# A change to a kernel

A Trainium2 kernel in raw Bass. Each change is traced through the code before it is run; then its result is given, and at the end why.

## The inputs

From the reference program:

~~~python
D_MODEL = 1024
BATCH = 1
SEQ = 256
DEPTH = 2
GRID_W = 64
CTX_LEN = 256
N_MIXERS = 3
N_MOD = 9
D_FF = 2816
MACARON_W = 0.5
NORM_EPS = 1e-6
NEG_INF = -1e9
DA_HEADS = 8
DA_HEAD_DIM = 64
DA_Q_BLOCK = 128
ROPE_BASE = 10000.0
ROPE_PAIRS = DA_HEAD_DIM // 4
NA_HEADS = 16
NA_HEAD_DIM = D_MODEL // NA_HEADS
NA_ROWS = 8
NA_COLS = 16
RW_HEAD = 64
RW_HEADS = D_MODEL // RW_HEAD
RW_DECAY_LORA = 64
RW_AAA_LORA = 64
RW_GATE_LORA = 160
RW_LN_EPS = 64e-5
RMS_EPS = 1e-6
Q_BLOCK = 128
MLA_HEADS = 4
MLA_NOPE = 64
MLA_ROPE = 32
MLA_V = 64
MLA_Q_LORA = 256
MLA_KV_LORA = 128
MLA_WIDTH = MLA_HEADS * MLA_V
ROPE_THETA = 10000.0
GDN_HEADS = 4
GDN_DK = 128
GDN_DV = 128
GDN_CONV = 4
GDN_CHUNK = 64
GDN_WIDTH = GDN_HEADS * GDN_DV
MOBA_HEADS = 4
MOBA_DH = 64
MOBA_BLOCK = 256
MOBA_TOPK = 3
MOBA_WIDTH = MOBA_HEADS * MOBA_DH
T5_BUCKETS = 32
T5_MAX_DIST = 2048
MIX_WIDTH = MLA_WIDTH + GDN_WIDTH + MOBA_WIDTH
IN_COLS = sum(IN_SIZES)
_drawn_inputs = setup_inputs
def setup_inputs(seed=0):
    out = dict(first_inputs(seed))
    for name, value in second_inputs(seed + 1).items():
        if name != "x":
            out[name + "_2"] = value
    return out
def setup_inputs(seed=0):
    import zlib
    import numpy as np
    out = dict(_drawn_inputs(seed))
    spreads = {}
    factors = {'da_subln_g': 3.15,
     'na_rpb': 5.884,
     'norm_w_2': 6.126,
     'mla_q_norm_2': 8.0,
     'mla_kv_norm_2': 8.0,
     'gdn_norm_w_2': 8.0,
     't5_table_2': 3.663,
     'final_norm_w_2': 2.808}
    for name, (base, spread) in spreads.items():
        noise = np.random.default_rng([zlib.crc32(name.encode()), seed]).standard_normal(out[name].shape)
        drawn = base * np.exp(spread * noise) if base else spread * noise
        out[name] = __import__('jax').numpy.asarray(drawn.astype(out[name].dtype))
    for name, factor in factors.items():
        out[name] = (out[name] * factor).astype(out[name].dtype)
    return out
~~~

## The kernel

This version passes the check below. Parts that the changes do not touch are left out, as marked.

~~~python
from contextlib import ExitStack, contextmanager
import numpy as np
import concourse.bass as bass
from concourse import mybir
F32 = mybir.dt.float32
F32R = mybir.dt.float32r
ALU = mybir.AluOpType
ACT = mybir.ActivationFunctionType
AX = mybir.AxisListType
P = 128
D = 1024
DC = D // P
# ... lines 13 to 20 left out
SLOT = DC * 256
# ... lines 22 to 113 left out
    def up(self, k=1):
        self.n += k
        return self.now()
# ... lines 117 to 122 left out
    def take(self):
        bank = self.first + self.n % self.count
        free = self.n // self.count
        if self.turn is not None:
            free = self.turn + free
        return bank, self.up(), free
# ... lines 129 to 131 left out
        before = [t.n for t, _ in tallies]
# ... lines 133 to 144 left out
def build(nc, A, out, const, tab_dram, rows_dram):
    with ExitStack() as ctx:
        def sb(name, shape):
            return ctx.enter_context(nc.sbuf_tensor(name, shape, F32))
        def sem(name):
            return ctx.enter_context(nc.semaphore(name))
        banks = ctx.enter_context(nc.psum_tensor("banks", [P, 8, 512], F32))
        psum = [banks[:, b, :] for b in range(8)]
        hT = sb("hT", [P, DC, T])
        with nc.sbuf_tensor("scratch", [P, 2 * DC * T], F32) as scratch:
            pass
        uR = ctx.enter_context(nc.sbuf_tensor("uR", [P, 2, DC, T], F32R))
        with nc.sbuf_tensor("gR", [P, 2, F0, T], F32R) as gR:
# ... lines 158 to 161 left out
        wh = ctx.enter_context(nc.sbuf_tensor("wh", [P, 2, SLOT], F32R))
        wl = ctx.enter_context(nc.sbuf_tensor("wl", [P, 2, SLOT], F32R))
# ... lines 164 to 172 left out
        half = sb("half", [P, 2, T])
        rootR = ctx.enter_context(nc.sbuf_tensor("rootR", [P, 2, 2 * TT], F32R))
        identR = ctx.enter_context(nc.sbuf_tensor("identR", [P, P], F32R))
        with nc.sbuf_tensor("ada_buf", [P, 768 + DC * ADA_N], F32) as ada_buf:
# ... lines 177 to 182 left out
        negm = sb("negm", [P, 2, 2, 2])
# ... lines 184 to 252 left out
        qsq = half[:, :, :].rearrange("p a (b n) -> p (a b) n", n=SEQ)
# ... lines 254 to 278 left out
        w_hi = sem("w_hi")
        w_lo = sem("w_lo")
# ... lines 281 to 289 left out
        w_half = sem("w_half")
# ... lines 291 to 322 left out
        sc_full = sem("sc_full")
# ... lines 324 to 332 left out
        negm_ready = sem("negm_ready")
# ... lines 334 to 427 left out
        def steps(text):
            words = [word.split("@") for word in text.split()]
            return [((a.split(".")[0], *map(int, a.split(".")[1:])), [int(b) for b in "".join(rest)]) for a, *rest in words]
        HY_PE_BANKS = steps("""
            W.5.1 W.7.1 W.6.0 W.6.1 W.14.0 W.14.1 W.4.0 W.4.1 St.1@2 W.3.0 W.3.1 W.0.0 W.0.1 W.11.0
            Di.1.0@3 Di.1.1@4 St.0@5 Gt@2 W.1.0 KK.0@6 Di.0.0@7 Cb.1@2 Cu@3 Cb.0@4 Ms@5 T.4.0@7 Di.0.1@3 W.9.0
            W.9.1 Md.1@7 Md.0@4 KK.1@5 TL.0@2 Mv.1@6 Mk.0@7 TY.0@3 Mv.0@2 Mk.1@6 Mp@7 QK.0@3 QK.1@2 L.1.0@6 W.8.0
            W.8.1 TL.1@3 P.1.0@65 W.2.0 TY.1@2 Mq.0@4 L.2.0@7 W.2.1 P.2.0@32 L.1.1@5 T.8.0@6 T.8.1@4 Mr.0@7 P.1.1@52
            L.3.0@3 Mq.1@6 L.2.1@4 W.15.0 Mr.1@3 P.3.0@25 P.2.1@64 W.15.1 L.4.0@3 W.13.0 L.3.1@2 P.4.0@54 As.0@6
            As.1@7 As.2@3 P.3.1@24 L.5.0@5 At.0@6 As.3@7 L.4.1@5 At.1@2 P.5.0@46 P.4.1@35 At.2@7 Av.0@2 L.6.0@4
            Av.1@6 Av.2@7 At.3@2 P.6.0@4 L.5.1@3 Av.3@5 W.13.1 P.5.1@76 W.12.0 L.6.1@2 F.1@4 W.12.1 F.2@3 F.3@5
            As.4@6 P.6.1@7 W.10.0 F.4@2 As.5@4 F.5@3 As.6@5 At.4@7 F.6@6 Av.4@2 As.7@3 At.5@4 At.6@7 Fs@5 Av.5@2
            W.10.1 Av.6@6 At.7@4 Fd.0@5 Fd.1@3 O.0.0 Av.7@2 O.0.1 O.0.2 O.0.3 O.1.0 O.1.1 O.2.0 O.2.1 O.3.0
            O.3.1""")
        HY_PE = [tok for tok, _ in HY_PE_BANKS]
        HY_ACT = [tok for tok, _ in steps("""
            Ld.0 We.5 Ld.1 We.7 S.5 Ld.2 We.6 S.7 We.14 Ld.3 S.6 Ld.4 We.4 Ld.5 We.3 S.4 Ld.6 We.0 S.3 We.11 Ld.7 Gt Ge
            We.1 Ld.8 T.4.0 De.1 De.0 Eg We.9 Ld.9 Mv.1 Mk.0 TY.0 Mv.0 Mk.1 L.1.0 We.8 Ld.10 TY.1 Mq.0 L.2.0 S.8
            We.2 Ld.11 L.1.1 T.8.0 T.8.1 L.3.0 Mq.1 L.2.1 We.15 Ld.12 L.4.0 L.3.1 As.0 As.1 L.5.0 At.0 As.2 L.4.1
            As.3 At.1 At.2 L.6.0 At.3 L.5.1 We.13 Ld.13 L.6.1 F.1 We.12 Ld.14 F.2 F.3 As.4 F.5 As.5 At.4 As.6 F.6
            At.5 As.7 At.6 U.0 We.10 U.2 At.7 U.4 U.6 Ld.15 Ld.16 Sq.0 Ld.17 Sq.1 Ld.18 Sq.2 Sq.3
            Ld.19""")]
        HY_DVE = [tok for tok, _ in steps("""
            Re.0 C.5 Re.1 C.7 Re.2 C.6 Re.3 St.1 Re.4 Di.1.1 C.4 Re.5 C.3 Di.1.0 Re.6 Sc.1.0 Sc.1.1 St.0 Ga Re.7
            Di.0.0 Gb Di.0.1 Sc.0.0 Cu Cb.1 Cb.0 Ms Re.8 Md.1 Md.0 KK.0 Me.1 Sc.0.1 TL.0 Xa.0 Re.9 Lm.1.0 Xt.0 QK.0
# ... lines 453 to 459 stand in the diff
            return l * len(same) + same.index(tok) + 1
        def last(l, order, *toks):
            return max(count(l, order, *tok) for tok in toks)
        def hy_products():
            plan, uses, full = {}, [0] * 8, dict.fromkeys("wg", 0)
            def take(key, kind, taken, counted=1):
                full[kind] += counted
                plan[key] = (taken, [uses[b] for b in taken], full[kind])
                for b in taken:
                    uses[b] += 1
            for l in range(LAYERS):
                for tok, taken in HY_PE_BANKS:
                    if tok[0] == "W":
                        b = HY_BLOCKS.index(tok[1])
                        if b == 0:
                            take((l, "W", tok[1]), "w", [0, 1])
                            take((l, "W", HY_BLOCKS[1]), "w", [2])
                        elif tok[2] == 0:
                            take((l, "W", tok[1]), "w", [(b + 1) % 2])
                    elif tok[0] == "O":
                        if tok[1] == 0 and tok[2] == 0:
                            for j in range(2):
                                take((l, "O", 0, j), "w", [j], j)
                        elif tok[1] == 3:
                            take((l, *tok), "w", [(6, 3)[tok[2]]])
                        elif tok[1] and tok[2] == 0:
                            take((l, "O", tok[1]), "w", [1 + tok[1]])
# ... lines 487 to 491 left out
        HY_DIAGS = [tok for tok in HY_DVE if tok[0] in ("Di", "Md", "Fd")]
        HY_STATS = [tok for tok in HY_DVE if tok[0] in ("St", "Ms", "Fs")]
        def hy_diag(tok):
            a = {"Di": lambda g, p: (8 * g + 4 * p, 4), "Md": lambda p: (16 + 2 * p, 2), "Fd": lambda p: (24 + 4 * p, 4)}[tok[0]](*tok[1:])
            return (*a, diags[HY_DIAGS.index(tok) % 2])
# ... lines 497 to 520 left out
        def da_products():
            plan, uses, full, turn = {}, [0] * 8, 0, 0
            def take(key, bank=None, counted=1):
                nonlocal full, turn
                full += counted
                if bank is None:
                    bank = turn % 2
                    turn += 1
                plan[key] = (bank, uses[bank], full)
                uses[bank] += 1
            for n in range(-8, -5):
                take(("unit", n), 6 if n == -6 else n + 10)
            for n in DA_STEPS:
                g, i = da_unit(n)
                if i is not None and n >= -5:
                    take(("unit", n), n + 10 if n < -4 else None)
                if da_rot(n) is not None:
                    take(("rot", n), 6 + n % 2 if n < 0 else None)
                for what, after in (("stats", 3), ("spread", 4)):
                    h = da_head(n, after)
                    if h is not None:
                        take((what, h), after - 1 if h == 6 else after + 1 if h == 7 else None)
                if n in DA_TURNS:
                    take(("turn", n), None, 0)
                if n == DA_PIECE:
                    take(("ada", n), None, 0)
# ... lines 547 to 553 stand in the diff
            for m in range(-8, 24):
                bank = 6 if m == -6 else m + 10 if m < -4 else turn % 2
                turn += m >= -4
                full += 1
                plan["unit", m] = (bank, uses[bank], full)
                uses[bank] += 1
                if m == NA_TURN:
                    bank = turn % 2
                    turn += 1
                    plan["turn", m] = (bank, uses[bank], full)
                    uses[bank] += 1
            return plan, uses
        NG, NG_USES = na_products()
        SC0, TR0 = 32, 32
        def fill_parts(st, j):
            if st == "na":
                return [(ada_buf[:, 1280:4864].rearrange("p (k n) -> p k n", k=7), 0, 7),
                        (probn[:, 0:1, 0:ADA_N], 7, 8)]
            if j == 0:
                return [(adaw[ADA_HEAD - 1], 0, DC)]
            return [(scratch[:, 9 * T:16 * T].rearrange("p (k n) -> p k n", k=7), 0, 7),
                    (bigc[:, 10:11, 0:ADA_N], 7, 8)]
        def chunks_of(parts):
            return [dst[:, k - k0, :] for dst, k0, k1 in parts for k in range(k0, k1)]
        SIZES = []
# ... lines 579 to 589 left out
        def _(sp):
# ... lines 591 to 598 left out
            def block_in(s, pairs):
                b = nblk.now()
                if not isinstance(b, int) or b >= 2:
                    sp.wait_ge(w_lo, b - 1)
# ... lines 603 to 724 left out
        def _(pe):
            gemm, small, opsum = Banks(0, 4), Banks(4, 2), Banks(6, 2)
            tl = {k: Tally() for k in ("u", "g", "w", "sq", "sum", "diag", "qkv", "v", "probn", "probT", "bias", "on",
                                       "vh", "aa", "ada", "adat", "p", "sq2", "half")}
# ... lines 729 to 799 left out
            def head_together(os, u0):
                w = weights(0, DC, 256)
                late = [x[:, 1, 0:DC * 256].rearrange("p (k n) -> p k n", k=DC) for x in (wh, wl)]
# ... lines 803 to 805 left out
                for k in range(DC):
# ... lines 807 to 815 left out
                    if k == 3:
                        head_mul(3)
                        pe.wait_ge(w_half, tl["half"].up())
# ... lines 819 to 840 left out
            def postnorm(st, c0):
# ... lines 842 to 868 left out
                to, n = run[run.index(st) + 1], FILLS.get(st, 0)
# ... lines 870 to 894 left out
            def weights(s, kc, width):
                pe.wait_ge(w_lo, tl["w"].up())
                return [w[:, s, 0:kc * width].rearrange("p (k n) -> p k n", k=kc) for w in (wh, wl)]
            def by_halves():
                pe.wait_ge(w_half, tl["half"].up())
                return [x[:, 0, :].rearrange("p (k n) -> p k n", k=DC) for x in (wh, wl)], (w_lo, tl["w"].up())
            def first_weights():
                w = weights(0, DC, 256)
                pe.wait_ge(w_half, tl["half"].up())
                return [w, [x[:, 1, 0:DC * 256].rearrange("p (k n) -> p k n", k=DC) for x in (wh, wl)]]
# ... lines 905 to 923 left out
            def da_heads():
# ... lines 925 to 940 left out
                for n in DA_STEPS:
# ... lines 942 to 957 left out
                    if 0 <= m < len(items):
# ... lines 959 to 963 left out
                        for j in range(2):
                            ins = mm(banks[:, 2 + m % 2 * 2 + j, 0:nk], it["q"][j], it["k"][j], start=True, stop=True)
                        ins.then_inc(sc_full, 1)
# ... lines 967 to 1025 left out
            def na_heads():
# ... lines 1027 to 1043 left out
                for m in NA_STEPS:
# ... lines 1045 to 1065 left out
                    if j == 0 and 0 <= n - 1 < NA_N:
# ... lines 1067 to 1072 left out
                        pe.wait_ge(probT_ready, probT0 + 2 * n)
                        for kt in range(TT):
                            for h in range(2):
                                ins = mm(psum[7][64 * h:64 * h + 64, it["tile"] * P:it["tile"] * P + P], it["v"][h][kt],
                                         probT[:, h, kt, :], start=(kt == 0), stop=(kt == TT - 1))
                        ins.then_inc(pv_done, 1)
                    if j == 0 and 0 <= n + 2 < NA_N:
                        b, it = n % 2, items[n + 2]
                        pe.wait_ge(qkv_ready, qkv0 + (n + 2) // 4 * 4 + 3 + it["pair"] % 2)
                        pe.wait_ge(sc_free[b], SC0 // 2 + (n + 2) // 2)
                        pe.wait_ge(bias_ready, n + 3)
                        for h in range(2):
                            mm(banks[:, 2 + 2 * b + h, :], it["q"][h], it["k"][h], start=True, stop=False)
                        for h in range(2):
                            ins = mm(banks[:, 2 + 2 * b + h, CTX:T], flip, maskb[:, h, :], start=False, stop=True)
                        ins.then_inc(sc_full, 1)
                    if 0 <= n < NA_N:
                        if j == 0:
                            pe.wait_ge(probn_ready, probn0 + n + 1)
                        pe.wait_ge(tr_free, TR0 + m)
                        for kt in range(TT):
                            ins = nc.tensor.transpose(psum[6][:, kt * P:kt * P + P], prob[:, n % 2, j, kt * P:kt * P + P], ident)
                        ins.then_inc(tr_full, 1)
                    if m == NA_OUT:
                        for b in range(2):
# ... lines 1098 to 1105 stand in the diff
                                               both(u2, k, slice(CTX, T)), k == 0, k == DC - 1)
                            if k == DC - 1:
                                ins.then_inc(gemm_full, 1)
                tl["qkv"].up(16)
                tl["v"].up(16)
                tl["probn"].up(NA_N)
                tl["probT"].up(2 * NA_N)
            def hybrid(l):
                if l:
                    prenorm()
                tl["vh"].up()
                u0 = tl["u"].n
                tl["u"].up(DC + 4)
                items = list(hy_items())
                rows = l * 4
                w = {}
                def take(*key):
                    taken, uses, _ = HP[(l, *key)]
                    for b, n in zip(taken, uses):
                        if n:
                            pe.wait_ge(hb_free[b], n)
                    return psum[taken[0]]
                def four(o, pairs):
                    for h in range(GH):
                        parts = pairs(h)
# ... lines 1131 to 1137 left out
                for tok in HY_PE:
                    kind, *at_ = tok
                    if kind == "W":
                        n, j = at_
                        b = HY_BLOCKS.index(n)
# ... lines 1143 to 1196 left out
                    elif kind in ("Di", "Fd"):
                        _, _, d = hy_diag(tok)
                        pe.wait_ge(hd_ready, l * len(HY_DIAGS) + HY_DIAGS.index(tok) + 1)
# ... lines 1200 to 1277 left out
                    elif kind == "Fs":
# ... lines 1279 to 1285 left out
                    elif kind == "Ms":
                        pe.wait_ge(we_done, last(l, HY_ACT, ("We", 0), ("We", 1)))
                        o = take(*tok)
                        for t in range(2):
                            for k in range(2):
                                mm(o[:, t:t + 1], half[:, 0, k * SEQ + t * P:k * SEQ + t * P + P], ones[:, 0:1],
                                   start=(k == 0), stop=(k == 1))
                        for t in range(2):
                            ins = mm(o[:, 2 + t:3 + t], half[:, 1, t * P:t * P + P], ones[:, 0:1], start=True, stop=True)
                        ins.then_inc(hg_full, 1)
                    elif kind == "Md":
                        _, _, d = hy_diag(tok)
                        pe.wait_ge(hd_ready, l * len(HY_DIAGS) + HY_DIAGS.index(tok) + 1)
# ... lines 1299 to 1339 left out
                    elif kind == "As":
# ... lines 1341 to 1359 left out
                    elif kind == "At":
                        i = at_[0]
                        nt = items[i]["tile"] + 1
                        pe.wait_ge(hprob_ready, count(l, HY_DVE, "At", i))
# ... lines 1364 to 1368 left out
                    elif kind == "Av":
                        i = at_[0]
                        it, t = items[i], items[i]["tile"]
                        if i < 4:
                            pe.wait_ge(mv_ready, last(l, HY_ACT, *[("Mv", kt) for kt in range(t + 1)]))
                        else:
                            pe.wait_ge(we_done, count(l, HY_ACT, "We", 14))
                        pe.wait_ge(hprobT_ready, count(l, HY_ACT, "At", i))
                        o = take(*tok)
                        for kt in range(t + 1):
                            for j in range(2):
                                ins = mm(o[64 * j:64 * j + 64, 0:P], it["v"][j][kt], hprobT[:, i % 2, j, kt, :],
                                         start=(kt == 0), stop=(kt == t))
                        ins.then_inc(hg_full, 1)
                    elif kind == "O":
                        b, j = at_
                        cols = slice(j * P, j * P + P)
                        if b == 0:
                            if j == 0:
                                w["out"] = weights(0, DC, 256)
                                w["two"] = [take("O", 0, c_) for c_ in range(2)]
                            pe.wait_ge(u_ready, u0 + DC + count(0, HY_DVE, "V", 2 * j))
                            for k in (2 * j, 2 * j + 1):
                                for c_ in range(2):
                                    ins = product_step(w["two"][c_][:, 0:SEQ], both(w["out"], k, slice(c_ * P, c_ * P + P)),
                                                       both(u2, k, slice(CTX, T)), k == 0, k == DC - 1)
# ... lines 1395 to 1401 stand in the diff
                        if b == 3:
                            w["o"] = take(*tok)
                        a = j * SEQ if b < 3 else 0
                        ins = product3(w["o"][:, a:a + SEQ],
                                       [(both(w["out"], k, cols), both(u2, k, slice(CTX, T)), None) for k in range(DC)])
                        if j or b == 3:
                            ins.then_inc(hw_full, 1)
            tl["g"].up(2)
            pe.wait_ge(const_in, 16)
            pe.wait_ge(x_in, 32)
            for k in range(DC):
                if k == 4:
                    pe.wait_ge(vec_in, 16 * 12)
                    o = sbank()
                    for j, r in enumerate((128, 89, 72, 96)):
                        ins = nc.tensor.transpose(o[:, j * P:j * P + r], vraw[0:r, j, :], ident[0:r, 0:r])
                    ins.then_inc(small_full, 1)
                b, _, _ = gemm.take()
                if k >= 4:
                    pe.wait_ge(h_ready, k - 3)
                o = psum[b]
                for t in range(TT):
                    ins = nc.tensor.transpose(o[:, t * P:t * P + P], stage[:, t, k * P:k * P + P], ident)
                ins.then_inc(gemm_full, 1)
            own_stats()
# ... lines 1427 to 1514 left out
        def _(act):
            gemm, small = Banks(0, 4), Banks(4, 2)
            own = Tally()
            tl = {k: Tally() for k in ("h", "var", "n", "g", "gm", "sq", "negm", "probn", "pv", "o", "vh", "aa", "head",
                                       "yadd", "w0", "w1", "split", "ada", "p")}
            def do(ins, *signals):
                ins.then_inc(act_step, 1)
                act.wait_ge(act_step, own.up())
                for s in signals:
                    act.sem_inc(s, 1)
# ... lines 1525 to 1573 left out
            def lead(s, n=SLOT):
                act.wait_ge(gemm_full, gemm.now())
                act.wait_ge(w_in[s], tl["w0" if s == 0 else "w1"].up(32))
                tl["split"].up()
                do(A_(wh[:, s, 0:n], wraw[:, s, 0:n], ACT.Copy), w_hi)
            def lead_next():
                b = tl["split"].n
                if b < len(SIZES):
                    lead(b % 2, SIZES[b])
            def lead_tail():
                s = tl["split"].n % 2
                act.wait_ge(w_in[s], tl["w0" if s == 0 else "w1"].up(32))
                do(A_(wh[:, s, TAIL:SLOT], wraw[:, s, TAIL:SLOT], ACT.Copy), n0_tail)
            def lead_front(a, e, ready):
                s = tl["split"].n % 2
                if ready is w_hi:
                    tl["split"].up()
                act.wait_ge(gemm_full, gemm.now())
                do(A_(wh[:, s, a:e], wraw[:, s, a:e], ACT.Copy), ready)
            def lead_halves():
                act.wait_ge(w_in[0], tl["w0"].up(32))
                lead_front(0, SLOT // 2, n0_half)
                lead_front(SLOT // 2, SLOT, w_hi)
            def lead_columns():
                s = tl["split"].n % 2
                assert SIZES[tl["split"].n] == SLOT
                tl["split"].up()
                act.wait_ge(gemm_full, gemm.now())
                act.wait_ge(w_in[s], tl["w0" if s == 0 else "w1"].up(32))
                for j, ready in enumerate((n1_half, w_hi)):
                    hi, raw = [x[:, s, :].rearrange("p (k n) -> p k n", k=DC)[:, :, j * P:j * P + P] for x in (wh, wraw)]
# ... lines 1605 to 1608 left out
            def da_heads():
# ... lines 1610 to 1612 left out
                negm0, probn0, pv0 = tl["negm"].n, tl["probn"].n, tl["pv"].n
                for n in DA_STEPS:
                    g, i = da_unit(n)
                    m = n + 1
                    if 0 <= m < len(items):
                        b, nk = m % 2, items[m]["nk"]
                        act.wait_ge(negm_ready, negm0 + m + 1)
                        if m >= 2:
                            act.wait_ge(probn_ready, probn0 + m - 1)
                        for j, total in enumerate((sums1[:, m:m + 1], rsum[:, b, 0, 1:2])):
                            do(A_(prob[:, b, j, 0:nk], banks[:, 2 + 2 * b + j, 0:nk], ACT.Exp, bias=negm[:, b, 1, j:j + 1],
# ... lines 1624 to 1656 left out
                tl["negm"].up(len(items))
                tl["probn"].up(len(items))
                tl["pv"].up(len(items))
            def na_heads():
                negm0, probn0, pv0 = tl["negm"].n, tl["probn"].n, tl["pv"].n
                for m in NA_STEPS:
                    g, i = da_unit(m)
                    n, j = divmod(m, 2)
                    if j == 0 and 0 <= n + 1 < NA_N:
                        b = (n + 1) % 2
                        act.wait_ge(negm_ready, negm0 + n + 2)
                        if n >= 1:
                            act.wait_ge(tr_full, TR0 + 2 * n)
                        for h in range(2):
                            do(A_(prob[:, b, h, :], banks[:, 2 + 2 * b + h, :], ACT.Exp, bias=negm[:, b, 1, h:h + 1],
# ... lines 1672 to 1687 left out
                    if 0 <= n < NA_N:
# ... lines 1689 to 1696 left out
                    elif m == NA_LEAD[1]:
                        lead_front(SLOT // 2, SLOT, w_hi)
# ... lines 1699 to 1701 left out
                tl["negm"].up(NA_N)
                tl["probn"].up(NA_N)
                tl["pv"].up(NA_N)
            def hybrid(l):
# ... lines 1706 to 1716 left out
                for tok in HY_ACT:
                    kind, *at_ = tok
                    if kind == "Ld":
                        b = at_[0]
                        key = ("W", HY_BLOCKS[b]) if b < 16 else ("O", b - 16, 1) if b in (16, 19) else ("O", b - 16)
# ... lines 1722 to 1726 left out
                    elif kind == "We":
# ... lines 1728 to 1731 left out
                        if n == HY_BLOCKS[0]:
                            o3, frees = banks[:, 0:2, 0:SEQ], [hb_free[0], hb_free[1]]
# ... lines 1734 to 1742 left out
                        elif n == 1:
                            do(A_(ckv, o[:, 0:SEQ], ACT.Copy), free)
                            act.wait_ge(hg_full, HP[l, "St", 0][2])
                            do(A_(half[:, 0, :], cq, ACT.Square))
                            do(A_(half[:, 1, 0:SEQ], ckv, ACT.Square), we_done)
# ... lines 1748 to 1822 left out
                    elif kind == "As":
                        i = at_[0]
                        b, nk = i % 2, items[i]["nk"]
                        act.wait_ge(peak_ready, count(l, HY_DVE, "As", i))
                        if i >= 2:
                            act.wait_ge(hg_full, HP[l, "At", i - 2][2])
                        o, free = product(hg_full, *tok)
                        for j in range(2):
                            do(A_(hprob[:, b, j, 0:nk], o[:, j * SEQ:j * SEQ + nk], ACT.Exp, bias=negm[:, b, 1, j:j + 1],
                                  accum_out=rsum[:, b, 0, j:j + 1]), *([free, hexp_ready] if j else []))
                    elif kind == "At":
# ... lines 1834 to 1850 left out
                    elif kind == "U":
                        k = at_[0]
                        act.wait_ge(hw_full, HP[l, "W", HY_BLOCKS[-1]][2])
                        if k == 0:
                            act.wait_ge(y_taken, last(l, HY_DVE, *[("Y", i) for i in range(4)]))
                        elif k == 6:
                            act.wait_ge(y_taken, last(l, HY_DVE, *[("Y", i) for i in range(4, 8)]))
                        else:
                            act.wait_ge(y_scaled, count(l, HY_DVE, "Fc", k // 2 - 1))
# ... lines 1860 to 1899 left out
            for st in run:
                c0, streams = shape_of(st)
                if st in SUB:
# ... lines 1903 to 1909 left out
                    elif FILLS.get(run[run.index(st) - 1]):
                        ada_out(fill_bank(st))
                if st.startswith("ffn"):
                    w = T - c0
                    one = "p (a n) -> p a n"
                    for part, kc in enumerate((F0, FC - F0)):
# ... lines 1916 to 1918 left out
                        def gate_pair(i, first, last):
                            for s in range(2):
# ... lines 1921 to 1923 left out
                                do(A_(half[:, s, 0:w], o[:, 0:w], ACT.Silu), silu_ready)
# ... lines 1925 to 1930 left out
                                do(A_(gR[:, 0, 2 * i + s:2 * i + s + 1, c0:T], half[:, s:s + 1, 0:w], ACT.Copy), gh_ready)
# ... lines 1932 to 1935 left out
                        with repeat(act, kc // 2 - sum(alone), (gemm, 4), (own, 6 + len(ada)), (tl["g"], 2), (tl["gm"], 2),
                                    (tl["w0"], 32), (tl["w1"], 32), (tl["split"], 2), *ada) as i:
                            ada_load(carries, n0, i)
                            for s in range(2):
# ... lines 1940 to 1942 left out
                                do(A_(half[:, s, 0:w], o[:, 0:w], ACT.Silu), silu_ready)
# ... lines 1944 to 1946 left out
                                do(A_(gR[:, 0, bass.ds(i * 2 + s + 2 * alone[0], 1), c0:T], half[:, s:s + 1, 0:w], ACT.Copy),
# ... lines 1948 to 1962 left out
                    for k in range(DC):
# ... lines 1964 to 1972 left out
                        if c0:
# ... lines 1974 to 1976 left out
                            elif k == DC - 1:
                                lead_front(SLOT // 2, SLOT, w_hi)
                        elif k == DC - 3:
                            lead_tail()
                        elif k == DC - 2:
                            lead_front(0, SLOT // 2, n0_half)
                            lead_front(SLOT // 2, TAIL, w_hi)
# ... lines 1984 to 1986 left out
                    if FILLS.get(st) == 2:
                        ada_out(fill_bank(run[run.index(st) + 1]))
# ... lines 1989 to 2013 left out
        def _(pool):
# ... lines 2015 to 2020 left out
            for st in run:
# ... lines 2022 to 2031 left out
                for tok in HY_STATS if st.startswith("hy") else ():
# ... lines 2033 to 2036 left out
                    elif tok[0] == "Fs":
# ... lines 2038 to 2042 left out
        def _(dve):
            gemm, small = Banks(0, 4), Banks(4, 2)
            own = Tally()
            tl = {k: Tally() for k in ("root", "wide", "silu", "exp", "pv", "aa", "sq", "sq2", "copy", "gy", "split", "uh", "gh", "ada", "half", "sums",
                                       "tail", "cols")}
            V = nc.vector
            def do(ins, *signals):
                ins.then_inc(vec_step, 1)
                dve.wait_ge(vec_step, own.up())
                for s in signals:
                    dve.sem_inc(s, 1)
# ... lines 2054 to 2104 left out
            def low(to, streams, k):
                a = slice(CTX * streams[0], T)
                if k == 1 and FILLS.get(run[run.index(to) - 1]) == 2:
# ... lines 2108 to 2111 left out
            def head_norm(to):
                rs, free = product(small)
                b = tl["split"].n + 1
# ... lines 2115 to 2133 left out
                dve.wait_ge(w_hi, tl["split"].up())
                rest_columns(b, 0, w_half)
                rest_columns(b, 1, w_lo)
# ... lines 2137 to 2151 left out
            def rest(s, n=SLOT):
                dve.wait_ge(w_hi, tl["split"].up())
                do(V.tensor_tensor(wl[:, s, 0:n], wraw[:, s, 0:n], wh[:, s, 0:n].bitcast(F32), ALU.subtract), w_lo)
            def rest_next():
                b = tl["split"].n
                if b < len(SIZES):
                    rest(b % 2, SIZES[b])
            def rest_columns(b, j, *signals, ks=slice(0, DC)):
                def half_of(x):
                    return x[:, b % 2, :].rearrange("p (k n) -> p k n", k=DC)[:, ks, j * P:j * P + P]
                do(V.tensor_tensor(half_of(wl), half_of(wraw), half_of(wh).bitcast(F32), ALU.subtract), *signals)
            def rest_halves():
                b = tl["split"].n
                dve.wait_ge(n0_half, tl["half"].up())
                rest_flat(b, 0, SLOT // 2, w_half)
                dve.wait_ge(w_hi, tl["split"].up())
                rest_flat(b, SLOT // 2, SLOT, w_lo)
            def rest_flat(b, a, e, *signals):
                s = b % 2
                do(V.tensor_tensor(wl[:, s, a:e], wraw[:, s, a:e], wh[:, s, a:e].bitcast(F32), ALU.subtract), *signals)
            def residual(st, c0, streams, chunk, to):
# ... lines 2173 to 2182 left out
                for k in range(DC - 1):
# ... lines 2184 to 2188 left out
                    elif k == DC - 3:
                        b = tl["split"].n
                        dve.wait_ge(w_hi, tl["split"].up())
# ... lines 2192 to 2197 left out
                    if feed and c0 and k == DC - 2:
                        b = tl["split"].n
                    elif feed and k == DC - 3:
                        b = tl["split"].n
# ... lines 2202 to 2206 left out
                elif feed:
                    dve.wait_ge(n0_half, tl["half"].up())
                    rest_flat(b, 0, SLOT // 2)
                else:
                    rest_flat(b, SLOT // 2, SLOT, w_lo)
# ... lines 2212 to 2214 left out
                if feed and c0:
                    dve.wait_ge(n0_half, tl["half"].up())
                    rest_flat(b, 0, SLOT // 4)
                elif feed:
                    dve.wait_ge(w_hi, tl["split"].up())
                    rest_flat(b, SLOT // 2, TAIL, w_lo)
# ... lines 2221 to 2231 left out
                else:
                    dve.wait_ge(n1_half, tl["cols"].up())
                    rest_columns(b + 1, 0, ks=slice(0, DC // 2))
# ... lines 2235 to 2242 left out
                if feed and c0:
                    dve.wait_ge(w_hi, tl["split"].up())
                    rest_flat(b, SLOT // 2, SLOT, w_lo)
                else:
                    rest_columns(b + 1, 0, w_half, ks=slice(DC // 2, DC))
# ... lines 2248 to 2264 left out
                if feed and c0:
                    dve.wait_ge(n1_half, tl["cols"].up())
                    rest_columns(b, 0, w_half)
# ... lines 2268 to 2282 left out
                dve.wait_ge(w_hi, tl["split"].up())
                rest_columns(b, 1, w_lo)
# ... lines 2285 to 2289 left out
            def da_heads():
                items = list(da_items())
                exp0, pv0 = tl["exp"].n, tl["pv"].n
                for n in DA_STEPS:
                    g, i = da_unit(n)
                    m = n + 1
                    if 0 <= m < len(items):
                        b, nk = m % 2, items[m]["nk"]
                        dve.wait_ge(sc_full, m + 1)
                        do(V.reduce_max(negm[:, b, 1, :], banks[:, 2 + 2 * b:4 + 2 * b, 0:nk], AX.X, negate=True), negm_ready)
# ... lines 2300 to 2323 left out
                    if i is not None:
# ... lines 2325 to 2329 left out
                        if j is not None:
# ... lines 2331 to 2333 left out
                            do(V.tensor_tensor(half[:, 0, 0:SEQ], psum[slot][:, 0:SEQ], c("sin"), ALU.mult), ga_free[slot])
                            do(V.tensor_tensor(x, x, c("cos"), ALU.mult))
                            do(V.tensor_tensor(x, x, half[:, 0, 0:SEQ], ALU.add), rope_ready)
# ... lines 2337 to 2346 left out
                        if n == max(25 + h, 4 * h + 9):
                            split_heads(h, 0)
                    if n in DA_TURNS:
                        slot = GA["turn", n][0]
                        ada_add(psum[slot], ga_free[slot])
                tl["exp"].up(len(items))
                tl["pv"].up(len(items))
                tl["sq"].up(8)
                obank[0] += 8
            def na_heads():
                items = list(na_items())
                exp0, pv0 = tl["exp"].n, tl["pv"].n
                def tables(n):
                    p, t = items[n]["pair"], items[n]["tile"]
                    if n:
                        dve.wait_ge(sc_full, SC0 + n)
                    if p == 0:
                        dve.wait_ge(rawb_in[0] if t else rawb_first, 16 * 2)
                    elif t == 0 and 2 * p == HH:
                        dve.wait_ge(rawb_in[1], 16 * 4)
                    raw = rawb[t][2 * p // HH][:, 2 * p % HH, 0:1]
                    raw = bass.AP(tensor=raw.tensor, offset=raw.offset,
                                  ap=[raw.ap[0], [T if t and 2 * p >= HH else SPAN, 2], [RPB_C, ROWS], [1, GRID_W]])
                    def over(name):
                        a = c(name)
                        return bass.AP(tensor=a.tensor, offset=a.offset, ap=[a.ap[0], [0, 2], [0, ROWS], [1, GRID_W]])
# ... lines 2373 to 2385 stand in the diff
                        do(V.reciprocal(rsum[:, b, 1, :], rsum[:, b, 0, :]))
                        for h in range(2):
                            x = prob[:, b, h, :]
                            do(V.tensor_scalar(x, x, rsum[:, b, 1, h:h + 1], None, ALU.mult), *([probn_ready] if h else []))
                    if m - 1 > -7 and split_unit(*da_unit(m - 1)):
                        rest_next()
                    p, r = divmod(m - 5, 4)
                    if r == 0 and 0 <= p < 8:
                        dve.wait_ge(pv_done, pv0 + 2 * p + 2)
# ... lines 2395 to 2400 stand in the diff
                    if i is not None:
                        if i >= 4:
                            slot, _, full = NG["unit", m]
                            dve.wait_ge(ga_full, full)
                            do(V.tensor_copy(vtok[:, i - 4, g * 256:g * 256 + 256], psum[slot][:, 0:256]), ga_free[slot], v_ready)
                        if m == -7:
                            rest_halves()
                    for p in range(8):
                        if m == max(25 + p, 4 * p + 7):
                            split_heads(p, CTX)
                    if m == NA_REST[0]:
                        dve.wait_ge(n0_half, tl["half"].up())
                        rest_flat(tl["split"].n, 0, SLOT // 2)
                    elif m == NA_REST[1]:
                        b = tl["split"].n
                        dve.wait_ge(w_hi, tl["split"].up())
                        rest_flat(b, SLOT // 2, SLOT, w_lo)
                tl["exp"].up(NA_N)
                tl["pv"].up(NA_N)
                obank[0] += 8
            def hybrid(l):
                if l:
                    pair_variance()
                    own_parts(CTX)
                    b = tl["split"].n
                    dve.wait_ge(w_hi, tl["split"].up())
                    rest_columns(b, 0, w_half)
                    first_norm("hy1", CTX, [1])
                    rest_columns(b, 1, w_lo)
# ... lines 2430 to 2452 left out
                for tok in HY_DVE:
                    kind, *at_ = tok
                    if kind == "Re":
# ... lines 2456 to 2477 left out
                    elif kind in ("Di", "Fd", "Md"):
                        a, nt, d = hy_diag(tok)
                        of = {"Di": ("St", *at_[0:1]), "Fd": ("Fs",), "Md": ("Ms",)}[kind]
                        n = HY_DIAGS.index(tok)
                        if n >= 2:
                            dve.wait_ge(hg_full, HP[(l, *HY_DIAGS[n - 2])][2])
                        dve.wait_ge(root_ready, root0 + HY_STATS.index(of) + 1)
# ... lines 2485 to 2571 left out
                    elif kind == "Fs":
                        o, free = product(hg_full, *tok)
                        statistics(o, free, [(24, 32, 0, 1.0 / P, EPS)])
                    elif kind == "Fz":
# ... lines 2576 to 2579 left out
                    elif kind == "Fc":
                        p = at_[0]
                        o, free = product(hg_full, "Fd", p)
# ... lines 2583 to 2600 left out
                    elif kind == "Mr":
# ... lines 2602 to 2604 left out
                        tmp = two(half[0:MLA_QK, 0, :])
                        do(V.tensor_tensor(tmp, two(o[0:MLA_QK, :]), rep(c("sin96")[0:MLA_QK, :], 2), ALU.mult), free)
                        do(V.tensor_tensor(x, x, rep(c("cos96")[0:MLA_QK, :], 2), ALU.mult))
                        do(V.tensor_tensor(x, x, tmp, ALU.add), mr_ready)
                    elif kind == "Mp":
                        o, free = product(hg_full, *tok)
                        do(V.tensor_tensor(half[64:96, 0, 0:SEQ], o[64:96, 0:SEQ], c("sin96")[64:96, :], ALU.mult), free)
                        do(V.tensor_tensor(half[64:96, 1, 0:SEQ], mk[64:96, 0, :], c("cos96")[64:96, :], ALU.mult))
                        do(V.tensor_tensor(mk[64:96, :, :], rep(half[64:96, 0, 0:SEQ], 4), rep(half[64:96, 1, 0:SEQ], 4),
                                           ALU.add), mp_ready)
                    elif kind == "As":
                        i = at_[0]
                        b, nk = i % 2, items[i]["nk"]
                        o, _ = product(hg_full, *tok)
                        do(V.reduce_max(negm[:, b, 1, :], two(o)[:, :, 0:nk], AX.X, negate=True), peak_ready)
                    elif kind == "At":
                        i = at_[0]
                        b, nk = i % 2, items[i]["nk"]
                        dve.wait_ge(hexp_ready, count(l, HY_ACT, "As", i))
                        do(V.reciprocal(rsum[:, b, 1, :], rsum[:, b, 0, :]))
                        for j in range(2):
                            x = hprob[:, b, j, 0:nk]
                            do(V.tensor_scalar(x, x, rsum[:, b, 1, j:j + 1], None, ALU.mult), *([hprob_ready] if j else []))
                    elif kind == "Y":
                        i = at_[0]
                        k, t = i // 2, items[i]["tile"]
                        o, free = product(hg_full, "Av", i)
# ... lines 2632 to 2637 stand in the diff
                        V.tensor_tensor(uR[:, 1, k:k + 2, CTX:T], yc[:, k:k + 2, :],
                                        uR[:, 0, k:k + 2, CTX:T].bitcast(F32), ALU.subtract).then_inc(u_ready, 1)
                    elif kind == "Ss":
                        b = at_[0]
                        dve.wait_ge(sq_ready, tl["sq"].up(4 if b == 1 else 2))
                        do(V.tensor_tensor(two(normsum), two(normsum), yT[:, 2 * b:2 * b + 2, CTX:T], ALU.add))
                        if b == 2:
                            tl["sq"].up(2)
                            dve.sem_inc(sum_ready, 1)
                    elif kind == "Oe":
                        b = at_[0]
                        x = hT[:, 2 * b:2 * b + 2, CTX:T]
                        def weighted(k):
                            if l == LAYERS - 1:
                                do(V.tensor_scalar(bigc[:, k, CTX:T], hT[:, k, CTX:T], vec[:, 1, V_FIN + k:V_FIN + k + 1], None,
                                                   ALU.mult))
                        if b == 3:
                            for j in range(2):
                                k = 2 * b + j
                                o, free = product(hw_full, "O", b, j)
                                do(V.tensor_tensor(hT[:, k, CTX:T], hT[:, k, CTX:T], o[:, 0:SEQ], ALU.add), free, h_ready)
                                weighted(k)
                        elif b == 0:
                            dve.wait_ge(hw_full, HP[l, "O", 0, 1][2])
                            do(V.tensor_tensor(x, x, banks[:, 0:2, 0:SEQ], ALU.add), hb_free[0], hb_free[1], h_ready, h_ready)
                        else:
                            o, free = product(hw_full, "O", b)
# ... lines 2665 to 2692 left out
            for j in range(2):
                do(V.tensor_tensor_reduce(half[:, 0, 0:64], lamv[:, 128 * j:128 * j + 64],
# ... lines 2695 to 2698 left out
            for st in run:
                c0, streams = shape_of(st)
                to = run[run.index(st) + 1] if st != run[-1] else None
                if st == run[0]:
                    head_norm(st)
                if st.startswith("ffn"):
# ... lines 2705 to 2707 left out
                    for part, kc in enumerate((F0, FC - F0)):
                        ada = [(tl["ada"], 1)] if st in ADA_STAGES else []
                        alone = [c0 > 0 and part == 0, c0 > 0]
                        def gate_pair(i, first, last):
                            for s in range(2):
# ... lines 2713 to 2715 left out
                                do(V.tensor_tensor(half[:, s, 0:w], half[:, s, 0:w], o[:, 0:w], ALU.mult),
# ... lines 2717 to 2723 left out
                                do(V.tensor_tensor(gR[:, 1, k:k + 1, c0:T], half[:, s:s + 1, 0:w],
# ... lines 2725 to 2729 left out
                        with repeat(dve, kc // 2 - sum(alone), (gemm, 4), (own, 6 + len(ada)), (tl["silu"], 2), (tl["gh"], 2),
                                    (tl["split"], 2), *ada) as i:
                            for s in range(2):
# ... lines 2733 to 2737 left out
                                do(V.tensor_tensor(half[:, s, 0:w], half[:, s, 0:w], o[:, 0:w], ALU.mult),
# ... lines 2739 to 2742 left out
                                do(V.tensor_tensor(gR[:, 1, k, c0:T], half[:, s:s + 1, 0:w],
# ... lines 2744 to 2820 left out
~~~

## The check

Each version is built for the chip and then run in the instruction-level simulator with its race detector on. The run must end, and the outputs must be finite and agree with the reference within bounds. A version can fail by a data race, a semaphore race, a deadlock, NaN or inf, wrong values, a read of memory that it has not written, or a refusal by the build. The simulator fills memory that was never written with NaN and refuses most reads of bytes that still belong to an earlier tile. The race detector takes semaphore waits and drains, with what follows from them, as order. Queue order serves between TensorE's matmuls and transposes, except in the row-tile case below; on another engine it does not order a compute instruction's write after an earlier compute instruction's read, whatever the distance. It also counts as data races, when nothing orders them, two engines on one PSUM bank and 32-partition quadrant, reads included; two matmuls from different row tiles of one tiling mode into one bank and quadrant; and two Pool instructions in which different Q7 cores both read or both write the same 16 partitions, the cores being counted from each operand's start partition. A wait on an engine's compute instruction covers its earlier compute instructions. Most reads of SBUF or PSUM bytes last written under another tensor's name are refused, padding included.

## Change 1, to the kernel above

~~~diff
--- before.py
+++ after.py
@@ -453,7 +453,7 @@
             Lm.2.0 KK.1 QK.1 Me.0 Mp TL.1 Xa.1 P.1.0 C.8 Lm.1.1 Lm.3.0 Xt.1 P.2.0 Lm.2.1 Re.10 P.1.1 Lm.4.0 Re.11
             Lm.3.1 Dv Mr.1 P.3.0 P.2.1 Mr.0 Lm.5.0 Re.12 Lm.4.1 P.4.0 As.0 As.1 Dq At.0 P.3.1 At.1 As.2 As.3 Lm.5.1
             Lm.6.0 At.2 P.5.0 At.3 Y.0 P.4.1 Y.2 Y.1 P.6.0 Lm.6.1 Y.3 P.5.1 Re.13 Re.14 P.6.1 As.4 F.4 At.4 As.5
-            As.6 At.5 Y.4 At.6 Fz As.7 Fs Y.5 At.7 Fd.0 Fd.1 Y.6 V.0 Fc.0 Fc.1 V.2 Y.7 V.4 V.6 Re.15 Oe.0 Re.16 Oe.1
+            As.6 At.5 Y.4 At.6 Fz As.7 Fs Y.5 At.7 Fd.0 Fd.1 Y.6 V.0 Fc.0 Fc.1 V.2 Y.7 V.4 V.6 Rc Oe.0 Re.16 Oe.1
             Re.17 Ss.1 Oe.2 Re.18 Ss.2 Oe.3""")]
         def count(l, order, *tok):
             same = [x for x in order if x[0] == tok[0]]
@@ -547,7 +547,9 @@
             return plan, uses
         GA, GA_USES = da_products()
         NA_STEPS = range(-8, 36)
-        NA_OUT = 28
+        NA_OUT = 26
+        NA_KS = [26, 27, 28, 29, 30, 31, 33, 35]
+        NA_EARLY = 24
         NA_N = 16
         def na_products():
             plan, uses, full, turn = {}, list(GA_USES), GA["spread", 7][2], 0
@@ -1098,8 +1100,8 @@
                             pe.wait_ge(ga_free[b], NG_USES[b])
                         w = weights(0, DC, 256)
                         os = [gbank() for c_ in range(2)]
-                    k = m - NA_OUT
-                    if 0 <= k < DC:
+                    if m in NA_KS:
+                        k = NA_KS.index(m)
                         pe.wait_ge(on_ready, tl["on"].up())
                         for c_ in range(2):
                             ins = product_step(os[c_][:, 0:SEQ], both(w, k, slice(c_ * P, c_ * P + P)),
@@ -1395,7 +1397,12 @@
                             if j == 3:
                                 ins.then_inc(hw_full, 1)
                             continue
-                        if j == 0:
+                        if b == 1:
+                            pe.wait_ge(*((w_lo, tl["w"].up()) if j else (w_half, tl["half"].up())))
+                            w["out"] = [x[:, 1, :].rearrange("p (k n) -> p k n", k=DC) for x in (wh, wl)]
+                            if j == 0:
+                                w["o"] = take("O", 1)
+                        elif j == 0:
                             w["out"] = weights(b % 2, DC, 256)
                             if b < 3:
                                 w["o"] = take("O", b)
@@ -2373,13 +2380,15 @@
                     x = maskb[:, :, :].rearrange("p h (r n) -> p h r n", r=ROWS)
                     do(V.tensor_tensor(x, raw, over("win"), ALU.mult))
                     do(V.tensor_tensor(x, x, over("notwin"), ALU.add), bias_ready)
+                def peak(n):
+                    b = n % 2
+                    dve.wait_ge(sc_full, SC0 + n + 1)
+                    do(V.reduce_max(negm[:, b, 1, :], banks[:, 2 + 2 * b:4 + 2 * b, :], AX.X, negate=True), negm_ready)
                 for m in NA_STEPS:
                     g, i = da_unit(m)
                     n, j = divmod(m, 2)
-                    if j == 0 and 0 <= n + 1 < NA_N:
-                        b = (n + 1) % 2
-                        dve.wait_ge(sc_full, SC0 + n + 2)
-                        do(V.reduce_max(negm[:, b, 1, :], banks[:, 2 + 2 * b:4 + 2 * b, :], AX.X, negate=True), negm_ready)
+                    if m < NA_EARLY and j == 0 and 0 <= n + 1 < NA_N:
+                        peak(n + 1)
                     if j == 0 and 0 <= n < NA_N:
                         b = n % 2
                         dve.wait_ge(exp_ready, exp0 + n + 1)
@@ -2395,6 +2404,8 @@
                         do(V.tensor_copy(bigc[:, p, CTX:T], psum[7][:, 0:SEQ]), o_taken, head_ready)
                     if j == 1 and 0 <= n + 3 < NA_N:
                         tables(n + 3)
+                    if m > NA_EARLY and j == 1 and 0 <= n + 2 < NA_N:
+                        peak(n + 2)
                     if m == NA_TURN:
                         slot = NG["turn", m][0]
                         ada_add(psum[slot], ga_free[slot])
@@ -2632,6 +2643,11 @@
                         dve.wait_ge(we_done, count(l, HY_ACT, "We", 2 if k < 2 else 15))
                         gate = (mgate if k < 2 else cgate)[:, k % 2, t * P:t * P + P]
                         do(V.tensor_tensor(yc[:, (0, 1, 6, 7)[k], t * P:t * P + P], o[:, 0:P], gate, ALU.mult), free, y_taken)
+                    elif kind == "Rc":
+                        b = tl["split"].n
+                        dve.wait_ge(w_hi, tl["split"].up())
+                        rest_columns(b, 0, w_half)
+                        rest_columns(b, 1, w_lo)
                     elif kind == "V":
                         k = at_[0]
                         dve.wait_ge(uh_ready, tl["uh"].up())
~~~

### Trace

1. The hunks, in diff order.
   - `HY_DVE`: `Re.15` becomes `Rc`.
   - Constants: `NA_OUT` 28 to 26, with new `NA_KS` and `NA_EARLY = 24`.
   - PE `na_heads`: the output product takes k from `NA_KS` (weight slot 0, two gemm banks, `on_ready`).
   - PE hybrid `O`: block 1 waits `w_half` for j = 0 and `w_lo` for j = 1, and reads slot 1 of `wh`/`wl`.
   - DVE `na_heads`: `peak(n)` is factored out (`sc_full`, `negm`, banks 2 to 5, `negm_ready`), called at even m below 24, and by a later hunk at odd m above 24.
   - DVE hybrid: an `Rc` branch splits one block by columns.

2. Which block does `Rc` split? For l = 1, `rest_columns(b, ...)` before the tokens handles one block. The list held 19 `Re` tokens; a layer has 16 W and 4 O blocks. PE's `first_weights` takes slot 0 by `w_lo` and half of slot 1 by `w_half`, so two blocks are ready ahead and `Re.k` is block k + 2. `Re.15` was therefore block 17, key O.1, in slot 1, which is the slot that PE now reads with `x[:, 1, :]`. The numbering agrees.

3. Do the counts of `w_half` and `w_lo` hold? `Rc` waits `w_hi` with one `tl["split"].up()`, then signals `w_half` once and `w_lo` once. PE raises `half` once at O.1.0 and `w` once at O.1.1, between O.0's `weights(0, ...)` and O.2's. The next `w_half` increment is the l = 1 prelude, on the same DVE, after `Rc`. `block_in` waits `w_lo` at b - 1, and `w_lo` still rises once per block, after both column writes because `do` waits on `vec_step`. Columns 0:128 are split before `w_half`, columns 128:256 before `w_lo`, and `cols` reads exactly those. `w["o"]` is taken at j = 0 as before, and the plan's `take((l, "O", 1))` is unchanged. This hunk closes.

4. Does the earlier output product stall? `split_heads(p, CTX)` runs at m = max(25 + p, 4p + 7): 25, 26, 27, 28, 29, 30, 31, 35. `NA_KS` is 26, 27, 28, 29, 30, 31, 33, 35. For k = 0 PE at 26 depends on DVE step 25. For k = 7 both are at 35. At m = 26 PE also waits `ga_free[b]` at `NG_USES[b]`; the last units are at m = 23 in the plan loop, and DVE frees its own there. The instruction that raises `on_ready` is left out, but the steps line up, and each product stands at the end of its PE step, after that step's scores and transposes.

5. Which items does `peak` now cover? The first call is under `if m < NA_EARLY and j == 0 and 0 <= n + 1 < NA_N`.
   - m = -2: n = -1, `peak(0)`.
   - m = 0: `peak(1)`.
   - m = 10: n = 5, `peak(6)`.
   - m = 22: n = 11, `peak(12)`.
   - m = 24: 24 < 24 is false, so no call; the old code took item 13 here.

   The second is under `if m > NA_EARLY and j == 1 and 0 <= n + 2 < NA_N`.
   - m = 23: 23 > 24 is false, no call.
   - m = 25: n = 12, `peak(14)`.
   - m = 27: n = 13, `peak(15)`.
   - m = 29: n + 2 = 16, outside.

   The items are 0 to 12, 14 and 15: fifteen calls, and item 13 has none. `negm_ready` gains 15 where it gained 16.

6. Does ACT need the sixteenth? At m = 2n it runs `act.wait_ge(negm_ready, negm0 + n + 2)` before exp of item n + 1.
   - m = 22: negm0 + 13, met by `peak(12)`.
   - m = 24: negm0 + 14, for item 13. Only `peak(14)`, at DVE m = 25, gives it.
   - m = 26: negm0 + 15, for item 14, given by `peak(15)` at DVE m = 27.
   - m = 28: negm0 + 16, for item 15. No printed increment remains in this stage.

7. Does the run get as far as m = 28, or stop at 24? `peak(14)` waits `sc_full` at SC0 + 15, the score of item 14, issued by PE at m = 24. That score needs `sc_free[0]` at SC0//2 + 7, from exp of the even items 0 to 12, and `bias_ready` at 15, from `tables(14)` at DVE m = 23. PE first does the PV of item 11, which waits `probT_ready`; where ACT makes the last of it is left out. If it comes after ACT's exp of 13, the cycle closes already at 24. Otherwise exp 13 runs with `negm[:, 1]` left from item 11.

8. Would that use be a data race first? ACT's exp 13 is ordered after `peak(14)`, which follows `sc_full` SC0 + 15, and so after score 13. `negm[:, 1]` was last written by `peak(11)`, earlier on DVE. `peak(14)` overwrites `negm[:, 0]` at m = 25, after DVE's m = 24 wait `exp_ready` at exp0 + 13, which covers item 12, its last reader. `peak(15)` at m = 27 follows the m = 26 wait exp0 + 14, so exp 13 has read `negm[:, 1]`. The reuse of `rsum[:, b, 0]` follows the reciprocal in the same way. No unordered access appears. The stale shift cancels in the softmax unless exp overflows.

9. Following it on from m = 28: ACT stands at negm0 + 16 with the count at negm0 + 15. DVE at m = 28 waits exp0 + 15, which is met by item 14. DVE at m = 30 has n = 15 and waits `exp_ready` at exp0 + 16, which needs ACT's exp of item 15. DVE is the engine whose `reduce_max` raises `negm_ready`, and it cannot reach any later one. ACT waits on DVE and DVE on ACT. PE stops too, at the latest at the transposes of item 15, which wait `probn_ready` at probn0 + 16.

10. Weighing: the `Rc` split and the `NA_KS` shift close. The gap at m = 24 loses one `negm_ready` on every schedule, so a hang at ACT's step 28 or, by hidden order, at 24 is certain. An overflow in the item 13 softmax, from the stale shift, is only possible. The forecast is a deadlock.

Verdict before the run: it deadlocks (chance of passing: 3 in 100).

### Result

The version deadlocked.

~~~text
DeadlockException: Deadlock detected!
simulate(): machine quiescent with 41 timeline(s) still parked — deadlock:
  core 0 I-14263: parked on SemWait { wait: SyncWait { sync_type: semaphore, id: 183, ant_name: Some("negm_ready"), wait_mode: sem_ge_imm, wait_value: Some(48), wait_reg: None }, receive_overhead_ns: 4 }
  core 0 I-16157: parked on SemWait { wait: SyncWait { sync_type: semaphore, id: 159, ant_name: Some("var_ready"), wait_mode: sem_ge_imm, wait_value: Some(18), wait_reg: None }, receive_overhead_ns: 35 }
  core 0 I-19336: parked on SemWait { wait: SyncWait { sync_type: semaphore, id: 136, ant_name: Some("uh_ready"), wait_mode: sem_ge_imm, wait_value: Some(53), wait_reg: None }, receive_overhead_ns: 7 }
[cut]
~~~

## Trying a fix

Steps 5, 6 and 9 found it. The `negm_ready` wait for 48 fits ACT at m = 28, negm0 likely 32. The `var_ready` 18 and `uh_ready` 53 waits are other timelines; the message is cut. `peak(13)` must run exactly once, so m = `NA_EARLY` needs the even branch.

~~~diff
--- before.py
+++ after.py
@@ -2388,5 +2388,5 @@
                     g, i = da_unit(m)
                     n, j = divmod(m, 2)
-                    if m < NA_EARLY and j == 0 and 0 <= n + 1 < NA_N:
+                    if m <= NA_EARLY and j == 0 and 0 <= n + 1 < NA_N:
                         peak(n + 1)
                     if j == 0 and 0 <= n < NA_N:
~~~

At m = 24, n = 12, so `peak(13)` runs before `peak(14)` at m = 25 and all sixteen items are covered once, in order. `tables(14)` at m = 23 already waits for the same `sc_full` count, so no new cycle opens there. Items 14 and 15 keep their earlier places. The remaining risk is a second fault behind left-out lines: the weight split that `NA_OUT` = 26 needs, or the `Rc` columns. A pass is likely. Chance of passing: 87 in 100.

The patched version passed the check.

The run confirms that `m <= NA_EARLY` cures the hang: `peak(13)` now runs at m = 24, as before the change; on a chip the patched version was not run. Nothing of the change is given up, and items 14 and 15 keep their earlier peaks. The try's "needs the even branch" is too strong: `m >= NA_EARLY - 1` in the odd branch would supply it too, at m = 23. The `Rc` and `NA_KS` hunks were not tested alone.

## Why change 1 failed

The rule comes from the code: each of the 16 items needs one `reduce_max` on DVE that raises `negm_ready`, because ACT counts one more before each exp. Before the change one call at every even step, with `0 <= n + 1 < NA_N` as its only bound, covered items 0 to 15 without a gap. The Trainium skill's "Debugging Trainium Hangs" lists unsatisfiable semaphore waits as a cause, so a chip would hang too.

The trace in hindsight. The forecast was right, and by the real cause: step 5 found the missing item and steps 6 and 9 carried it to the wait.

Step 8 overstates: "The stale shift cancels in the softmax unless exp overflows" is false. If item 11's maximum lies far enough above item 13's scores, every exp underflows, the sum is 0 and the reciprocal fails. The patched version has no stale shift, since `peak(13)` rewrites `negm`.

Step 7 left open a stop at m = 24, on left-out ACT lines. The wait value in the message, with `negm0` very likely 32, places the stop at m = 28. Step 9 lets DVE run on to its `exp_ready` wait at m = 30. The message shows a timeline parked on `uh_ready` at 53, a wait that in the printed lines only DVE makes, so DVE very likely stopped sooner, at a wait in left-out lines. The missing `negm_ready` count is the same either way.

Step 2's block numbering and step 4's link from `split_heads` to `on_ready` also rest on left-out lines; the passing run supports both.

To carry over. When a loop's one call is split into two ranges with different index offsets around a threshold, list the indices each range covers at the threshold and compare the number of signals with the consumer's waits.
